# Rebuild the first-key one-hot in token-major layout in the dense gate stage

A Trainium2 kernel in Tile, reviewed for correctness before it was run.

## The reference

~~~python
import math
import jax, jax.numpy as jnp
from jax import lax
import numpy as np
D_MODEL = 1024
BATCH = 1
SEQ = 1024
DEPTH = 1
HEAD_DIM = 64
N_Q_HEADS = 8
N_KV_HEADS = 2
GROUP = N_Q_HEADS // N_KV_HEADS
ATTN_WIDTH = N_Q_HEADS * HEAD_DIM
KV_WIDTH = N_KV_HEADS * HEAD_DIM
WINDOW = 128
BLOCK = 128
ROT_DIM = HEAD_DIM // 4
ROPE_THETA = 500000.0
CONV_WIDTH = D_MODEL - ATTN_WIDTH
CONV_K = 3
PROJ_WIDTH = ATTN_WIDTH + 2 * KV_WIDTH + 3 * CONV_WIDTH
MIX_WIDTH = ATTN_WIDTH + CONV_WIDTH
N_KEYS = 128
N_EXPERTS = N_KEYS * N_KEYS
PEER_HEADS = 8
PEER_QDIM = 256
PEER_HALF = PEER_QDIM // 2
PEER_TOPK = 16
PEER_CHUNK = 128
DN_ALPHA = (2.0 * DEPTH) ** 0.25
DN_BETA = (8.0 * DEPTH) ** -0.25
LN_EPS = 1e-5
kernel_name = "hymba_swa_sink_shortconv_peer_deepnorm"
def layer_norm(x, g, b):
    xf = x.astype(jnp.float32)
    mu = jnp.mean(xf, axis=-1, keepdims=True)
    xc = xf - mu
    var = jnp.mean(xc * xc, axis=-1, keepdims=True)
    return (xc * lax.rsqrt(var + LN_EPS) * g + b).astype(x.dtype)
def rope_tables(positions, dtype):
    inv_freq = ROPE_THETA ** (-jnp.arange(0, ROT_DIM, 2, dtype=jnp.float32) / ROT_DIM)
    ang = positions.astype(jnp.float32)[..., None] * inv_freq
    return jnp.cos(ang)[:, :, None, :].astype(dtype), jnp.sin(ang)[:, :, None, :].astype(dtype)
def partial_rope(t, cos, sin):
    r1 = t[..., :ROT_DIM // 2]
    r2 = t[..., ROT_DIM // 2:ROT_DIM]
    return jnp.concatenate([r1 * cos - r2 * sin, r2 * cos + r1 * sin, t[..., ROT_DIM:]], axis=-1)
def sliding_window_attention_sinks(q, k, v, sinks):
    B, S = q.shape[0], q.shape[1]
    nb = S // BLOCK
    qb = q.reshape(B, nb, BLOCK, N_KV_HEADS, GROUP, HEAD_DIM)
    pad = ((0, 0), (BLOCK, 0), (0, 0), (0, 0))
    kp = jnp.pad(k, pad).reshape(B, nb + 1, BLOCK, N_KV_HEADS, HEAD_DIM)
    vp = jnp.pad(v, pad).reshape(B, nb + 1, BLOCK, N_KV_HEADS, HEAD_DIM)
    kc = jnp.concatenate([kp[:, :-1], kp[:, 1:]], axis=2)
    vc = jnp.concatenate([vp[:, :-1], vp[:, 1:]], axis=2)
    s = jnp.einsum('bnqhgd,bnkhd->bnhgqk', qb, kc).astype(jnp.float32) * (HEAD_DIM ** -0.5)
    qi = jnp.arange(BLOCK)[:, None]
    kj = jnp.arange(2 * BLOCK)[None, :]
    diff = qi + BLOCK - kj
    band = (diff >= 0) & (diff < WINDOW)
    key_abs = jnp.arange(nb)[:, None, None] * BLOCK + kj[None] - BLOCK
    mask = band[None] & (key_abs >= 0)
    s = jnp.where(mask[None, :, None, None], s, -jnp.inf)
    sink = sinks.astype(jnp.float32).reshape(N_KV_HEADS, GROUP)[None, None, :, :, None, None]
    m = jnp.maximum(jnp.max(s, axis=-1, keepdims=True), sink)
    p = jnp.exp(s - m)
    p = p / (jnp.sum(p, axis=-1, keepdims=True) + jnp.exp(sink - m))
    o = jnp.einsum('bnhgqk,bnkhd->bnqhgd', p.astype(v.dtype), vc)
    return o.reshape(B, S, ATTN_WIDTH)
def causal_depthwise_conv3(u, w):
    up = jnp.pad(u, ((0, 0), (CONV_K - 1, 0), (0, 0)))
    return up[:, :-2] * w[0] + up[:, 1:-1] * w[1] + up[:, 2:] * w[2]
def hybrid_mixer(h, cos, sin, w_in, b_in, attn_sinks, conv_w, w_out, b_out):
    B, S, _ = h.shape
    proj = h @ w_in + b_in
    o1 = ATTN_WIDTH
    o2 = o1 + KV_WIDTH
    o3 = o2 + KV_WIDTH
    o4 = o3 + CONV_WIDTH
    o5 = o4 + CONV_WIDTH
    q = proj[..., :o1].reshape(B, S, N_Q_HEADS, HEAD_DIM)
    k = proj[..., o1:o2].reshape(B, S, N_KV_HEADS, HEAD_DIM)
    v = proj[..., o2:o3].reshape(B, S, N_KV_HEADS, HEAD_DIM)
    gate_b = proj[..., o3:o4]
    gate_c = proj[..., o4:o5]
    xc = proj[..., o5:]
    q = partial_rope(q, cos, sin)
    k = partial_rope(k, cos, sin)
    y_attn = sliding_window_attention_sinks(q, k, v, attn_sinks)
    y_conv = gate_b * causal_depthwise_conv3(gate_c * xc, conv_w)
    y = jnp.concatenate([y_attn, y_conv], axis=-1)
    return y @ w_out + b_out
def peer_ffn(h, w_pq, sub_keys1, sub_keys2, u_experts, v_experts):
    B, S, D = h.shape
    T = B * S
    xt = h.reshape(T, D)
    q = (xt @ w_pq).reshape(T, PEER_HEADS, PEER_QDIM)
    s1 = jnp.einsum('thd,nd->thn', q[..., :PEER_HALF], sub_keys1)
    s2 = jnp.einsum('thd,nd->thn', q[..., PEER_HALF:], sub_keys2)
    v1, i1 = lax.top_k(s1, PEER_TOPK)
    v2, i2 = lax.top_k(s2, PEER_TOPK)
    cand = (v1[..., :, None] + v2[..., None, :]).reshape(T, PEER_HEADS, PEER_TOPK * PEER_TOPK)
    sc, pos = lax.top_k(cand, PEER_TOPK)
    e = (jnp.take_along_axis(i1, pos // PEER_TOPK, axis=-1) * N_KEYS
         + jnp.take_along_axis(i2, pos % PEER_TOPK, axis=-1))
    g = jax.nn.softmax(sc.astype(jnp.float32), axis=-1).astype(h.dtype)
    nc = T // PEER_CHUNK
    kk = PEER_HEADS * PEER_TOPK
    xs = xt.reshape(nc, PEER_CHUNK, D)
    es = e.reshape(nc, PEER_CHUNK, kk)
    gs = g.reshape(nc, PEER_CHUNK, kk)
    def chunk(args):
        xc, ec, gc = args
        u = jnp.take(u_experts, ec, axis=0)
        a = jax.nn.gelu(jnp.einsum('tkd,td->tk', u, xc), approximate=False)
        vv = jnp.take(v_experts, ec, axis=0)
        return jnp.einsum('tk,tkd->td', gc * a, vv)
    out = lax.map(chunk, (xs, es, gs))
    return out.reshape(B, S, D)
def setup_inputs(seed: int = 0) -> dict:
    key = jax.random.key(seed)
    ks = jax.random.split(key, 20)
    f32 = jnp.float32
    nrm = lambda k, shape, scale: jax.random.normal(k, shape, f32) * scale
    x = jax.random.normal(ks[0], (BATCH, SEQ, D_MODEL), f32)
    offs = jax.random.randint(ks[1], (BATCH, 1), 0, 1024, dtype=jnp.int32)
    positions = (jnp.arange(SEQ, dtype=jnp.int32)[None, :] + offs).astype(jnp.int32)
    return {
        "x": x,
        "positions": positions,
        "w_in": nrm(ks[2], (DEPTH, D_MODEL, PROJ_WIDTH), D_MODEL ** -0.5),
        "b_in": nrm(ks[3], (DEPTH, PROJ_WIDTH), 0.02),
        "attn_sinks": nrm(ks[4], (DEPTH, N_Q_HEADS), 0.5),
        "conv_w": nrm(ks[5], (DEPTH, CONV_K, CONV_WIDTH), CONV_K ** -0.5),
        "w_out": nrm(ks[6], (DEPTH, MIX_WIDTH, D_MODEL), MIX_WIDTH ** -0.5 * DN_BETA),
        "b_out": nrm(ks[7], (DEPTH, D_MODEL), 0.02),
        "ln1_g": 1.0 + nrm(ks[8], (DEPTH, D_MODEL), 0.02),
        "ln1_b": nrm(ks[9], (DEPTH, D_MODEL), 0.02),
        "w_pq": nrm(ks[10], (DEPTH, D_MODEL, PEER_HEADS * PEER_QDIM), D_MODEL ** -0.5),
        "sub_keys1": nrm(ks[11], (DEPTH, N_KEYS, PEER_HALF), PEER_HALF ** -0.5),
        "sub_keys2": nrm(ks[12], (DEPTH, N_KEYS, PEER_HALF), PEER_HALF ** -0.5),
        "u_experts": nrm(ks[13], (DEPTH, N_EXPERTS, D_MODEL), D_MODEL ** -0.5),
        "v_experts": nrm(ks[14], (DEPTH, N_EXPERTS, D_MODEL), (PEER_HEADS * PEER_TOPK) ** -0.5 * DN_BETA),
        "ln2_g": 1.0 + nrm(ks[15], (DEPTH, D_MODEL), 0.02),
        "ln2_b": nrm(ks[16], (DEPTH, D_MODEL), 0.02),
    }
def reference(x, positions, w_in, b_in, attn_sinks, conv_w, w_out, b_out, ln1_g, ln1_b,
              w_pq, sub_keys1, sub_keys2, u_experts, v_experts, ln2_g, ln2_b):
    cos, sin = rope_tables(positions, x.dtype)
    h = x
    for l in range(DEPTH):
        mix = hybrid_mixer(h, cos, sin, w_in[l], b_in[l], attn_sinks[l], conv_w[l], w_out[l], b_out[l])
        h = layer_norm(DN_ALPHA * h + mix, ln1_g[l], ln1_b[l])
        ff = peer_ffn(h, w_pq[l], sub_keys1[l], sub_keys2[l], u_experts[l], v_experts[l])
        h = layer_norm(DN_ALPHA * h + ff, ln2_g[l], ln2_b[l])
    return h
_drawn_inputs = setup_inputs
def setup_inputs(seed=0):
    import zlib
    import numpy as np
    out = dict(_drawn_inputs(seed))
    spreads = {}
    factors = {'b_in': 4.243,
     'attn_sinks': 8.0,
     'b_out': 3.563,
     'ln1_g': 2.957,
     'ln1_b': 2.812,
     'sub_keys1': 2.698,
     'sub_keys2': 2.703,
     'u_experts': 2.924,
     'ln2_g': 2.865,
     'ln2_b': 2.858}
    for name, (base, spread) in spreads.items():
        noise = np.random.default_rng([zlib.crc32(name.encode()), seed]).standard_normal(out[name].shape)
        drawn = base * np.exp(spread * noise) if base else spread * noise
        out[name] = __import__('jax').numpy.asarray(drawn.astype(out[name].dtype))
    for name, factor in factors.items():
        out[name] = (out[name] * factor).astype(out[name].dtype)
    return out
~~~

## The kernel before

This version passed the check below.

~~~python
import math
from contextlib import ExitStack
import numpy as np
import concourse.bacc as bacc
import concourse.bass as bass
import concourse.tile as tile
from concourse import mybir
from concourse.bass_utils import run_bass_kernel_spmd
from concourse.masks import make_identity
from concourse._compat import with_exitstack
F32 = mybir.dt.float32
F32R = mybir.dt.float32r
F16 = mybir.dt.float16
BF16 = mybir.dt.bfloat16
I32 = mybir.dt.int32
U32 = mybir.dt.uint32
AF = mybir.ActivationFunctionType
ALU = mybir.AluOpType
AX = mybir.AxisListType
PS = bass.MemoryType.PSUM
DR = bass.MemoryType.DRAM
P = 128
T = 1024
D = 1024
NJ = D // P
NB = T // P
HD = 64
NQH = 8
NH = 8
TOPK = 16
ROT = 16
ALPHA = 2.0 ** 0.25
EPS = 1e-5
NEG = -1.0e30
LOW = -3.0e38
MAGIC = 12582912.0
INV_FREQ = [float(np.float32(500000.0 ** (-i / ROT))) for i in range(0, ROT, 2)]
GROUPS = [[0, 1], [2, 3], [4, 5], [6, 7]]
DENSE = [0, 1, 2, 3, 4]
ROWS = [5, 6, 7]
D0 = DENSE[0]
ND = len(DENSE)
TD = ND * P
HALVES = [256, TD - 256] if TD > 512 else [TD]
NMAX = max(len(g) for g in GROUPS) * P
NC = 128
QUAD = 4
TG = 32
OT = 8
HB = 64
GSCALE = 2.0 ** 15
NGATHER = 4
TK = 6
ORDER = (0, 1)
AHEAD = 8
NW = 5
WIDTH = [TOPK // (a + 1) for a in range(TOPK)]
START = [sum(WIDTH[:a]) for a in range(TOPK)]
NCAND = sum(WIDTH)
def _pieces(value, bits, count):
    out = []
    for i in range(count - 1):
        m, e = math.frexp(value)
        p = math.ldexp(math.floor(m * 2 ** bits), e - bits)
        out.append(p)
        value -= p
    out.append(float(np.float32(value)))
    return out
@with_exitstack
def block_kernel(ctx: ExitStack, tc: tile.TileContext, d, out):
    nc = tc.nc
    act = nc.scalar.activation
    V = nc.vector
    G = nc.gpsimd
    const = ctx.enter_context(tc.tile_pool(name="const", bufs=1))
    dram = ctx.enter_context(tc.tile_pool(name="dram", bufs=1, space=DR))
    keep = ctx.enter_context(tc.tile_pool(name="keep", bufs=1))
    h1d = dram.tile([NB, P, D], F32, name="h1d")
    hTd = dram.tile([2, P, NJ, TD], F32, name="hTd")
    gd = dram.tile([TD // TG, P, NC, TG], F32, name="gd")
    ident = const.tile([P, P], F32, name="ident")
    make_identity(nc, ident)
    idx, gw, e12 = {}, {}, {}
    def layer_norm(o, src, par, small, sums=None):
        s = small.tile([P, 8], F32, name="lnst", bufs=2)
        junk = small.tile([P, D], F16, name="junk")
        if sums is None:
            act(junk, src, AF.Copy, accum_out=s[:, 0:1])
        else:
            V.tensor_reduce(s[:, 0:1], sums, axis=AX.X, op=ALU.add)
        V.tensor_scalar(s[:, 1:2], s[:, 0:1], -1.0 / D, None, op0=ALU.mult)
        act(junk, src, AF.Square, bias=s[:, 1:2], accum_out=s[:, 2:3])
        V.tensor_scalar(s[:, 3:4], s[:, 2:3], 1.0 / D, EPS, op0=ALU.mult, op1=ALU.add)
        act(s[:, 4:5], s[:, 3:4], AF.Sqrt)
        V.reciprocal(s[:, 5:6], s[:, 4:5])
        V.tensor_tensor(s[:, 6:7], s[:, 5:6], s[:, 5:6], op=ALU.mult)
        V.tensor_tensor(s[:, 6:7], s[:, 6:7], s[:, 3:4], op=ALU.mult)
        V.tensor_scalar(s[:, 6:7], s[:, 6:7], -0.5, 1.5, op0=ALU.mult, op1=ALU.add)
        V.tensor_tensor(s[:, 5:6], s[:, 5:6], s[:, 6:7], op=ALU.mult)
        V.scalar_tensor_tensor(o, src, s[:, 1:2], par[0], op0=ALU.add, op1=ALU.mult)
        V.scalar_tensor_tensor(o, o, s[:, 5:6], par[1], op0=ALU.mult, op1=ALU.add)
    def split(dh, dl, src, eng=nc.vector):
        act(dh, src, AF.Copy)
        eng.tensor_tensor(dl, src, dh.bitcast(F32), op=ALU.subtract)
    ln2d = d["lnp"].rearrange("(o a) e -> o a e", o=1)
    tk = ctx.enter_context(tc.tile_pool(name="tk", bufs=1))
    with ExitStack() as s1:
        p1 = s1.enter_context(tc.tile_pool(name="p1", bufs=1))
        gb = s1.enter_context(tc.tile_pool(name="gb", bufs=1))
        p2 = s1.enter_context(tc.tile_pool(name="p2", bufs=1))
        pk = s1.enter_context(tc.tile_pool(name="pk", bufs=2, space=PS))
        pm = s1.enter_context(tc.tile_pool(name="pm", bufs=2, space=PS))
        pt = s1.enter_context(tc.tile_pool(name="pt", bufs=2, space=PS))
        bias = p1.tile([P, 26], F32, name="bias")
        nc.sync.dma_start(bias, d["bias"])
        def topk16(vals, inds, src, scr, n):
            V.max(vals[:, 0:8], src)
            V.max_index(inds[:, 0:8], vals[:, 0:8], src)
            V.match_replace(scr[:, :n], vals[:, 0:8], src, LOW)
            V.max(vals[:, 8:16], scr[:, :n])
            V.max_index(inds[:, 8:16], vals[:, 8:16], scr[:, :n])
        def tree(m, o):
            V.tensor_tensor(m[:, :, 0:8], m[:, :, 0:8], m[:, :, 8:16], op=ALU.add)
            V.tensor_tensor(m[:, :, 0:4], m[:, :, 0:4], m[:, :, 4:8], op=ALU.add)
            V.tensor_tensor(m[:, :, 0:2], m[:, :, 0:2], m[:, :, 2:4], op=ALU.add)
            V.tensor_tensor(o, m[:, :, 0], m[:, :, 1], op=ALU.add)
        def gates_of_all(tb, e1, e2, g):
            f3 = gb.tile([P, 3, P], F32, name="f3")
            ei = gb.tile([P, P], I32, name="ei")
            V.tensor_copy(f3[:, 0], e1.rearrange("p h k -> p (h k)"))
            V.tensor_copy(ei, e2.rearrange("p h k -> p (h k)"))
            V.tensor_scalar(ei, ei, 7, None, op0=ALU.bitwise_and)
            V.tensor_copy(f3[:, 2], ei)
            V.tensor_tensor(f3[:, 1], e2.rearrange("p h k -> p (h k)"), f3[:, 2], op=ALU.subtract)
            tp = pk.tile([P, 4, P], F32, name="pk")
            for i in range(3):
                nc.tensor.transpose(tp[:, i], f3[:, i], ident)
            nc.tensor.transpose(tp[:, 3], g.rearrange("p h k -> p (h k)"), ident)
            iT = gb.tile([P, 5, P], F16, name="iT", bufs=2)
            act(iT[:, 0:3], tp[:, 0:3], AF.Copy)
            act(iT[:, 3], tp[:, 3], AF.Copy, scale=GSCALE)
            V.scalar_tensor_tensor(iT[:, 4], tp[:, 3], GSCALE, iT[:, 3], op0=ALU.mult, op1=ALU.subtract)
            def wide(o, i, n, step, t0):
                wshp = [P, n, HB // OT, OT]
                V.tensor_tensor(o.rearrange("p n (a t) -> p n a t", t=OT),
                                iT[:, i, t0:t0 + HB].rearrange("p (a t) -> p a t", t=OT)[:, None].to_broadcast(wshp),
                                keys[:, 0:n * step:step, None, :].to_broadcast(wshp), op=ALU.is_equal)
            shp = [P, P, OT]
            for t0 in range(0, P, TG):
                if t0 % HB == 0:
                    da = gb.tile([P, 16, HB], F16, name="da")
                    wide(da, 1, 16, 8, t0)
                    db = gb.tile([P, 3, 8, HB], F16, name="db")
                    wide(db[:, 0], 2, 8, 1, t0)
                    for i in (1, 2):
                        V.tensor_tensor(db[:, i], db[:, 0], iT[:, 2 + i, None, t0:t0 + HB].to_broadcast([P, 8, HB]),
                                        op=ALU.mult)
                st = [gb.tile([P, NC // 2, TG], F32, name="st", bufs=3) for _ in range(2)]
                for t1 in range(t0, t0 + TG, OT):
                    ts = slice(t1, t1 + OT)
                    td = slice(t1 % HB, t1 % HB + OT)
                    def mk(name):
                        return gb.tile(shp, F16, name=name, tag="hot", bufs=4)
                    o1, oh, ol = mk("o1"), mk("oh"), mk("ol")
                    V.tensor_tensor(o1, iT[:, 0, None, ts].to_broadcast(shp), keys, op=ALU.is_equal)
                    for o, i in ((oh, 1), (ol, 2)):
                        V.tensor_tensor(o.rearrange("p (a b) t -> p a b t", b=8),
                                        da[:, :, None, td].to_broadcast([P, 16, 8, OT]),
                                        db[:, i, None, :, td].to_broadcast([P, 16, 8, OT]), op=ALU.mult)
                    for t2 in range(0, OT, 4):
                        ps = pk.tile([P, 4, P], F32, name="pk")
                        for t in range(4):
                            nc.tensor.matmul(ps[:, t], oh[:, :, t2 + t], o1[:, :, t2 + t], start=True, stop=False)
                            nc.tensor.matmul(ps[:, t], ol[:, :, t2 + t], o1[:, :, t2 + t], start=False, stop=True)
                        tt = t1 - t0 + t2
                        for z in range(2):
                            act(st[z][:, :, tt:tt + 4].rearrange("p n t -> p t n"),
                                ps[:, :, z * 64:(z + 1) * 64], AF.Copy, scale=1.0 / GSCALE)
                    yield
                for z in range(2):
                    nc.sync.dma_start(gd[((tb - D0) * P + t0) // TG, :, z * 64:(z + 1) * 64], st[z])
        def product_keys(tb, v16, i16):
            cand = tk.tile([P, NH, NCAND], F32, name="cand")
            for a in range(8):
                w = WIDTH[a]
                V.tensor_tensor(cand[:, :, START[a]:START[a] + w], v16[:, 1, :, 0:w],
                                v16[:, 0, :, a:a + 1].to_broadcast([P, NH, w]), op=ALU.add)
            V.tensor_tensor(cand[:, :, START[8]:], v16[:, 0, :, 8:16],
                            v16[:, 1, :, 0:1].to_broadcast([P, NH, 8]), op=ALU.add)
            sc = tk.tile([P, NH, TOPK], F32, name="sc")
            pi = tk.tile([P, NH, TOPK], U32, name="pi")
            scr = tk.tile([P, P], F32, name="scr2", bufs=2)
            for h in range(NH):
                topk16(sc[:, h], pi[:, h], cand[:, h], scr, NCAND)
                if h % 2:
                    yield
            g = (keep if tb in ROWS else tk).tile([P, NH, TOPK], F32, name=f"g{tb}" if tb in ROWS else "g")
            V.tensor_tensor(g, sc, sc[:, :, 0:1].to_broadcast([P, NH, TOPK]), op=ALU.subtract)
            act(g, g, AF.Exp)
            gs = tk.tile([P, NH], F32, name="gs")
            V.tensor_reduce(gs, g, axis=AX.X, op=ALU.add)
            V.reciprocal(gs, gs)
            V.tensor_tensor(g, g, gs[:, :, None].to_broadcast([P, NH, TOPK]), op=ALU.mult)
            pf = tk.tile([P, NH, TOPK], F16, name="pf")
            V.tensor_copy(pf, pi)
            fi = tk.tile([P, 2, NH, TOPK], F16, name="fi")
            V.tensor_copy(fi, i16)
            df = tk.tile([P, 2, NH, TOPK], F16, name="df")
            V.tensor_copy(df[:, :, :, 0:1], fi[:, :, :, 0:1])
            V.tensor_tensor(df[:, :, :, 1:], fi[:, :, :, 1:], fi[:, :, :, :-1], op=ALU.subtract)
            e1 = tk.tile([P, NH, TOPK], F16, name="e1")
            e2 = tk.tile([P, NH, TOPK], F16, name="e2")
            HH = NH // 2
            for q in range(2):
                hs = slice(q * HH, (q + 1) * HH)
                shp = [P, HH, TOPK, TOPK]
                def mk(name):
                    return tk.tile(shp, F16, name=name, tag="dec", bufs=4)
                x1, x2 = mk("x1"), mk("x2")
                act(x1, df[:, 0, hs, :, None].to_broadcast(shp), AF.Copy)
                act(x2, df[:, 1, hs, :, None].to_broadcast(shp), AF.Copy)
                ge = mk("ge")
                V.tensor_tensor(ge, pf[:, hs, None, :].to_broadcast(shp), thr[:, None].to_broadcast(shp), op=ALU.is_ge)
                V.tensor_tensor(x1, x1, ge, op=ALU.mult)
                tree(x1, e1[:, hs])
                yield
                V.tensor_tensor(ge, ge, dst[:, None].to_broadcast(shp), op=ALU.mult)
                b = tk.tile([P, HH, TOPK], F16, name="b")
                tree(ge, b)
                V.tensor_tensor(b, pf[:, hs], b, op=ALU.subtract)
                yield
                g2 = mk("g2")
                V.tensor_tensor(g2, b[:, :, None, :].to_broadcast(shp), rnk[:, None].to_broadcast(shp), op=ALU.is_ge)
                V.tensor_tensor(x2, x2, g2, op=ALU.mult)
                tree(x2, e2[:, hs])
                yield
            e12[tb] = (e1, e2)
            gw[tb] = g
            if tb in ROWS:
                ef = tk.tile([P, NH, TOPK], F32, name="ef")
                V.scalar_tensor_tensor(ef, e1, 128.0, e2, op0=ALU.mult, op1=ALU.add)
                ix = keep.tile([P, NH * TOPK], I32, name=f"ix{tb}")
                V.tensor_copy(ix, ef.rearrange("p h k -> p (h k)"))
                idx[tb] = ix
            else:
                yield from gates_of_all(tb, e1, e2, g)
        NM = NMAX
        kT = p1.tile([P, 2, P + NM], F32, name="kT")
        utail = p1.tile([P, 4, 2], F32, name="utail")
        V.memset(utail, 0.0)
        vprev = None
        best = {}
        side = iter(())
        loads = []
        def weights(c):
            raw = p2.tile([P, NJ, P], F32, name="raw", tag="raw", bufs=4)
            loads.append(nc.sync.dma_start(raw, d["wall"][c]))
            wh = p2.tile([P, NJ, P], F32R, name="wh", bufs=2)
            wl = p2.tile([P, NJ, P], F32R, name="wl", bufs=2)
            split(wh, wl, raw, G)
            return wh, wl
        def project(c, mov, n, w=None):
            wh, wl = w or weights(c)
            ps = pm.tile([P, 512], F32, name="mm")
            mh, ml = mov
            for j in range(NJ):
                for i, (w, m) in enumerate(((wh, mh), (wh, ml), (wl, mh))):
                    nc.tensor.matmul(ps[:, :n], w[:, j], m[:, j, :n], start=(j == 0 and i == 0),
                                     stop=(j == NJ - 1 and i == 2))
            next(side, None)
            if c % 3:
                next(side, None)
            return ps
        def spans(gi):
            blocks = GROUPS[gi]
            return blocks, len(blocks), len(blocks) * P, blocks[0] * P
        def rows_in(gi):
            blocks, nb, n, t0 = spans(gi)
            first = weights(0)
            xh = p2.tile([P, NJ, NM], F32R, name="xh", tag="T", bufs=4)
            xl = p2.tile([P, NJ, NM], F32R, name="xl", tag="T", bufs=4)
            for j in range(0, NJ, 2):
                raw = p2.tile([P, 2, NM], F32, name="rawx", tag="raw", bufs=4)
                nc.sync.dma_start(raw[:, :, :n], d["xT"][:, j:j + 2, t0:t0 + n])
                split(xh[:, j:j + 2, :n], xl[:, j:j + 2, :n], raw[:, :, :n])
            qkv = p1.tile([P, nb, 768], F32, name="qkv", tag="qkv")
            for c in range(6):
                ps = project(c, (xh, xl), n, None if c else first)
                cT = p2.tile([P, NM], F32, name="cT", bufs=2)
                act(cT[:, :n], ps[:, :n], AF.Identity, bias=bias[:, c:c + 1])
                tp = pt.tile([P, 4, P], F32, name="tp")
                for b in range(nb):
                    nc.tensor.transpose(tp[:, b], cT[:, b * P:(b + 1) * P], ident)
                act(qkv[:, :, c * P:(c + 1) * P], tp[:, :nb], AF.Copy)
            return xh, xl, qkv
        def scores(gi, b, qkv):
            tb = GROUPS[gi][b]
            if b == 0 and gi:
                last = P * len(GROUPS[gi - 1])
                V.tensor_copy(kT[:, :, 0:P], kT[:, :, last:last + P])
            qk = qkv[:, b, 0:640].rearrange("p (h e) -> p h e", e=HD)
            ra = p1.tile([P, 10, ROT], F32, name="ra", bufs=2)
            rb = p1.tile([P, 10, ROT], F32, name="rb", bufs=2)
            V.tensor_tensor(ra, qk[:, :, 0:ROT], cs[:, tb:tb + 1].to_broadcast([P, 10, ROT]), op=ALU.mult)
            V.tensor_tensor(rb, qk[:, :, 0:ROT], sn[:, tb:tb + 1].to_broadcast([P, 10, ROT]), op=ALU.mult)
            V.tensor_tensor(qk[:, :, 0:8], ra[:, :, 0:8], rb[:, :, 8:16], op=ALU.subtract)
            V.tensor_tensor(qk[:, :, 8:16], ra[:, :, 8:16], rb[:, :, 0:8], op=ALU.add)
            kd = p1.tile([P, 2, 2, HD], F32, name="kd", bufs=2)
            V.tensor_copy(kd, qk[:, 8:10, None].to_broadcast([P, 2, 2, HD]))
            vn = p1.tile([P, P], F32, name="vn", bufs=3)
            V.tensor_copy(vn, qkv[:, b, 640:768])
            tp = pt.tile([P, 4, P], F32, name="tp")
            for c in range(4):
                nc.tensor.transpose(tp[:, c], qkv[:, b, c * P:(c + 1) * P], ident)
            qT = p1.tile([P, 4, P], F32, name="qT")
            act(qT, tp, AF.Copy, scale=HD ** -0.5)
            tp = pt.tile([P, 4, P], F32, name="tp")
            for c in range(2):
                nc.tensor.transpose(tp[:, c], kd[:, c].rearrange("p a e -> p (a e)"), ident)
            act(kT[:, :, (b + 1) * P:(b + 2) * P], tp[:, 0:2], AF.Copy)
            first = tb == 0
            k0 = P if first else 0
            nk = 2 * P - k0
            nm = p1.tile([P, NQH], F32, name="nm", bufs=2)
            den = p1.tile([P, NQH], F32, name="den", bufs=2)
            S = []
            for hp in range(2):
                s = p1.tile([P, 4, nk], F32, name="S", tag="t4k", bufs=TK)
                sp = [pm.tile([P, 2, 256], F32, name=f"sp{z}", tag="sp", bufs=2) for z in range(2)]
                for z in range(2):
                    nc.tensor.matmul(sp[z][:, :, :nk], identb, maskb[:, None, k0:].to_broadcast([P, 2, nk]),
                                     start=True, stop=False)
                for hh in range(2):
                    pr = 2 * hp + hh
                    for z in range(2):
                        zs = slice(z * HD, (z + 1) * HD)
                        nc.tensor.matmul(sp[z][:, hh, :nk], qT[zs, pr], kT[zs, pr // 2, b * P + k0:(b + 2) * P],
                                         start=False, stop=(hh == 1))
                h0 = 4 * hp
                for z in range(2):
                    V.tensor_reduce(nm[:, h0 + z:h0 + 4:2], sp[z][:, :, :nk], axis=AX.X, op=ALU.max, negate=True)
                V.tensor_tensor(nm[:, h0:h0 + 4], nm[:, h0:h0 + 4], nsinks[:, h0:h0 + 4], op=ALU.min)
                for z in range(2):
                    for hh in range(2):
                        h4 = 2 * hh + z
                        act(s[:, h4], sp[z][:, hh, :nk], AF.Exp, bias=nm[:, h0 + h4:h0 + h4 + 1],
                            accum_out=den[:, h0 + h4:h0 + h4 + 1])
                S.append(s)
            se = p1.tile([P, NQH], F32, name="se", bufs=2)
            V.tensor_tensor(se, sinks, nm, op=ALU.add)
            act(se, se, AF.Exp)
            V.tensor_tensor(den, den, se, op=ALU.add)
            V.reciprocal(den, den)
            return S, den, vn, k0, nk
        def values(b, y, S, den, vn, k0, nk):
            nonlocal vprev
            yh, yl = y
            po = pm.tile([P, NQH, HD], F32, name="po", tag="sp", bufs=2)
            for hp in range(2):
                pT = p1.tile([P, 4, nk], F32, name="pT", tag="t4k", bufs=TK)
                for hh in range(2):
                    tp = pt.tile([P, 2, nk], F32, name="tp")
                    for z in range(2):
                        for kk in range(0, nk, P):
                            nc.tensor.transpose(tp[:, z, kk:kk + P], S[hp][:, 2 * hh + z, kk:kk + P], ident)
                    act(pT[:, 2 * hh:2 * hh + 2], tp, AF.Copy)
                for h4 in range(4):
                    h = 4 * hp + h4
                    vs = slice((h // 4) * HD, (h // 4 + 1) * HD)
                    for kk in range(0, nk, P):
                        vt = vn if kk == nk - P else vprev
                        nc.tensor.matmul(po[:, h], pT[:, h4, kk:kk + P], vt[:, vs],
                                         start=(kk == 0), stop=(kk == nk - P))
            vprev = vn
            ya = p1.tile([P, NQH, HD], F32, name="ya")
            V.tensor_tensor(ya, po, den[:, :, None].to_broadcast([P, NQH, HD]), op=ALU.mult)
            tp = pt.tile([P, 4, P], F32, name="tp")
            for c in range(4):
                nc.tensor.transpose(tp[:, c], ya[:, 2 * c:2 * c + 2].rearrange("p a e -> p (a e)"), ident)
            split(yh[:, 0:4, b * P:(b + 1) * P], yl[:, 0:4, b * P:(b + 1) * P], tp)
        def conv(gi, c, x, y):
            blocks, nb, n, t0 = spans(gi)
            xh, xl = x
            yh, yl = y
            pc = project(10 + c, (xh, xl), n)
            gc = p2.tile([P, NM], F32, name="cT", bufs=2)
            act(gc[:, :n], pc[:, :n], AF.Identity, bias=bias[:, 10 + c:11 + c])
            px = project(14 + c, (xh, xl), n)
            u = p1.tile([P, NM + 2], F32, name="u")
            V.tensor_copy(u[:, 0:2], utail[:, c])
            V.scalar_tensor_tensor(u[:, 2:n + 2], px[:, :n], bias[:, 14 + c:15 + c], gc[:, :n],
                                   op0=ALU.add, op1=ALU.mult)
            V.tensor_copy(utail[:, c], u[:, n:n + 2])
            cv = p1.tile([P, NM], F32, name="cv")
            act(cv[:, :n], u[:, 0:n], AF.Copy, scale=convw[:, c, 0:1])
            for t in (1, 2):
                V.scalar_tensor_tensor(cv[:, :n], u[:, t:t + n], convw[:, c, t:t + 1], cv[:, :n],
                                       op0=ALU.mult, op1=ALU.add)
            pg = project(6 + c, (xh, xl), n)
            V.scalar_tensor_tensor(cv[:, :n], pg[:, :n], bias[:, 6 + c:7 + c], cv[:, :n],
                                   op0=ALU.add, op1=ALU.mult)
            split(yh[:, 4 + c, :n], yl[:, 4 + c, :n], cv[:, :n])
        def mixed(gi, y):
            blocks, nb, n, t0 = spans(gi)
            yh, yl = y
            r = p1.tile([P, nb, D], F32, name="r", tag="r")
            rsum = p1.tile([P, nb, 8], F32, name="rsum", bufs=2)
            with tc.issue_after(loads[-1].ins):
                nc.sync.dma_start(r, d["x"][t0:t0 + n].rearrange("(b p) e -> p b e", p=P))
            for c in range(8):
                ps = project(18 + c, (yh, yl), n)
                mT = p2.tile([P, NM], F32, name="cT", bufs=2)
                act(mT[:, :n], ps[:, :n], AF.Identity, bias=bias[:, 18 + c:19 + c])
                tp = pt.tile([P, 4, P], F32, name="tp")
                for b in range(nb):
                    nc.tensor.transpose(tp[:, b], mT[:, b * P:(b + 1) * P], ident)
                for b in range(nb):
                    rc = r[:, b, c * P:(c + 1) * P]
                    V.scalar_tensor_tensor(rc, rc, ALPHA, tp[:, b], op0=ALU.mult, op1=ALU.add,
                                           accum_out=rsum[:, b, c:c + 1])
            return r, rsum
        def normed(gi, r, rsum):
            blocks, nb, n, t0 = spans(gi)
            hh_ = p2.tile([P, NJ, NM], F32R, name="hh", tag="T", bufs=4)
            hl_ = p2.tile([P, NJ, NM], F32R, name="hl", tag="T", bufs=4)
            for b, tb in enumerate(blocks):
                layer_norm(r[:, b], r[:, b], (ln1[:, 0], ln1[:, 1]), p1, rsum[:, b])
                nc.sync.dma_start(h1d[tb], r[:, b])
                for q in range(2):
                    tp = pt.tile([P, 4, P], F32, name="tp")
                    for j in range(4):
                        nc.tensor.transpose(tp[:, j], r[:, b, (4 * q + j) * P:(4 * q + j + 1) * P], ident)
                    split(hh_[:, 4 * q:4 * q + 4, b * P:(b + 1) * P], hl_[:, 4 * q:4 * q + 4, b * P:(b + 1) * P], tp)
            lo, hi = [f(t for t in blocks if t in DENSE) if any(t in DENSE for t in blocks) else None
                      for f in (min, max)]
            if lo is not None:
                dsl = slice((lo - D0) * P, (hi + 1 - D0) * P)
                ssl = slice((lo - blocks[0]) * P, (hi + 1 - blocks[0]) * P)
                nc.sync.dma_start(hTd[0, :, :, dsl], hh_[:, :, ssl].bitcast(F32))
                nc.sync.dma_start(hTd[1, :, :, dsl], hl_[:, :, ssl].bitcast(F32))
            return hh_, hl_
        def keys_of(gi, h):
            blocks, nb, n, t0 = spans(gi)
            hh_, hl_ = h
            v16 = [tk.tile([P, 2, NH, TOPK], F32, name="v16", bufs=4) for b in range(nb)]
            i16 = [tk.tile([P, 2, NH, TOPK], U32, name="i16", bufs=4) for b in range(nb)]
            for c in range(16):
                ps = project(26 + c, (hh_, hl_), n)
                qq = p2.tile([P, NM], F32, name="cT", bufs=2)
                act(qq[:, :n], ps[:, :n], AF.Copy)
                sp = pt.tile([P, 4, P], F32, name="tp")
                for b in range(nb):
                    nc.tensor.matmul(sp[:, b], qq[:, b * P:(b + 1) * P], skT[:, c % 2], start=True, stop=True)
                for b in range(nb):
                    scr = tk.tile([P, P], F32, name="scr", bufs=2)
                    topk16(v16[b][:, c % 2, c // 2], i16[b][:, c % 2, c // 2], sp[:, b], scr, P)
            for b, tb in enumerate(blocks):
                best[tb] = (v16[b], i16[b])
        def chosen(gi):
            for tb in sorted(GROUPS[gi], key=lambda t: t in ROWS):
                yield from product_keys(tb, *best[tb])
        xin = rows_in(0)
        skT = const.tile([P, 2, P], F32, name="skT")
        nc.sync.dma_start(skT, d["skT"].rearrange("s p n -> p s n"))
        mask = p1.tile([P, 2 * P], F32, name="mask")
        G.memset(mask, 0.0)
        G.affine_select(out=mask, in_=mask, pattern=[[1, 2 * P]], compare_op=ALU.is_gt, fill=NEG,
                        base=0, channel_multiplier=-1)
        G.affine_select(out=mask, in_=mask, pattern=[[-1, 2 * P]], compare_op=ALU.is_ge, fill=NEG,
                        base=P, channel_multiplier=1)
        maskb = p1.tile([P, 2 * P], BF16, name="maskb")
        G.tensor_copy(maskb, mask)
        identb = p1.tile([P, P], BF16, name="identb")
        G.tensor_copy(identb, ident)
        convw = p1.tile([P, 4, 3], F32, name="convw")
        nc.sync.dma_start(convw, d["convw"])
        sinks = p1.tile([P, NQH], F32, name="sinks")
        nc.sync.dma_start(sinks, d["sinks"].to_broadcast([P, NQH]))
        nsinks = p1.tile([P, NQH], F32, name="nsinks")
        V.tensor_scalar(nsinks, sinks, -1.0, None, op0=ALU.mult)
        ln1 = p1.tile([P, 2, D], F32, name="ln1")
        nc.gpsimd.dma_start(ln1, d["lnp"].rearrange("(o a) e -> o a e", o=1)[:, 0:2].to_broadcast([P, 2, D]))
        thr = tk.tile([P, TOPK, TOPK], F16, name="thr")
        dst = tk.tile([P, TOPK, TOPK], F16, name="dst")
        rnk = tk.tile([P, TOPK, TOPK], F16, name="rnk")
        for r in range(TOPK):
            G.memset(thr[:, r], float(START[r]) if r else -1.0)
            G.memset(dst[:, r], float(START[r] - START[r - 1]) if r else 0.0)
            G.memset(rnk[:, r], float(r) if r else -1.0)
        keys = gb.tile([P, P, OT], F16, name="keys")
        G.iota(keys, pattern=[[1, P], [0, OT]], base=0, channel_multiplier=0,
               allow_small_or_imprecise_dtypes=True)
        cs = p1.tile([P, NB, ROT], F32, name="cs")
        sn = p1.tile([P, NB, ROT], F32, name="sn")
        posi = p1.tile([P, NB], I32, name="posi")
        nc.sync.dma_start(posi, d["pos"])
        posf = p1.tile([P, NB], F32, name="posf")
        V.tensor_copy(posf, posi)
        ang = p1.tile([P, NB, 8], F32, name="ang")
        for i, f in enumerate(INV_FREQ):
            V.tensor_scalar(ang[:, :, i], posf, f, None, op0=ALU.mult)
        n = p1.tile([P, NB, 8], F32, name="n")
        for scale, bits, count in ((4096.0, 7, 4), (1.0, 11, 3)):
            full = 2.0 * math.pi * scale
            V.tensor_scalar(n, ang, float(np.float32(1.0 / full)), MAGIC, op0=ALU.mult, op1=ALU.add)
            V.tensor_scalar(n, n, MAGIC, None, op0=ALU.subtract)
            for c in _pieces(full, bits, count):
                V.scalar_tensor_tensor(ang, n, -c, ang, op0=ALU.mult, op1=ALU.add)
        lim = float(np.nextafter(np.float32(math.pi), np.float32(0)))
        V.tensor_scalar(ang, ang, lim, -lim, op0=ALU.min, op1=ALU.max)
        act(sn[:, :, 0:8], ang, AF.Sin)
        V.tensor_scalar(n, ang, float(np.float32(math.pi / 2)), float(np.float32(2 * math.pi)),
                        op0=ALU.is_gt, op1=ALU.mult)
        V.tensor_scalar(ang, ang, float(np.float32(math.pi / 2)), None, op0=ALU.add)
        V.tensor_tensor(ang, ang, n, op=ALU.subtract)
        V.tensor_scalar(ang, ang, lim, -lim, op0=ALU.min, op1=ALU.max)
        act(cs[:, :, 0:8], ang, AF.Sin)
        V.tensor_copy(sn[:, :, 8:16], sn[:, :, 0:8])
        V.tensor_copy(cs[:, :, 8:16], cs[:, :, 0:8])
        for gi, blocks in enumerate(GROUPS):
            xh, xl, qkv = xin
            y = [p2.tile([P, NJ, NM], F32R, name=f"y{z}", tag="T", bufs=4) for z in range(2)]
            a = scores(gi, 0, qkv)
            conv(gi, 0, (xh, xl), y)
            b = scores(gi, 1, qkv)
            conv(gi, 1, (xh, xl), y)
            values(0, y, *a)
            conv(gi, 2, (xh, xl), y)
            values(1, y, *b)
            conv(gi, 3, (xh, xl), y)
            r, rsum = mixed(gi, y)
            if gi + 1 < len(GROUPS):
                xin = rows_in(gi + 1)
            h = normed(gi, r, rsum)
            keys_of(gi, h)
            for _ in side:
                pass
            side = chosen(gi)
    with ExitStack() as s2:
        gp = s2.enter_context(tc.tile_pool(name="gp", bufs=1, reuse_waits="tile"))
        pd = s2.enter_context(tc.tile_pool(name="pd", bufs=6, space=PS, reuse_waits="tile"))
        pg = s2.enter_context(tc.tile_pool(name="pg", bufs=1, space=PS, reuse_waits="tile"))
        dh = s2.enter_context(tc.tile_pool(name="dh", bufs=1, reuse_waits="tile"))
        dn = s2.enter_context(tc.tile_pool(name="dn", bufs=1, reuse_waits="tile"))
        lens = HALVES
        offs = [sum(lens[:i]) for i in range(len(lens))]
        hT = [dh.tile([P, NJ, TD], F32R, name=f"hT{z}") for z in range(2)]
        for j in range(NJ):
            for z in range(2):
                with tc.issue_after(loads[j - NJ].ins), tc.high_priority():
                    nc.sync.dma_start(hT[z][:, j].bitcast(F32), hTd[z, :, j])
        accT = None
        def second_norm(tb, src):
            par = []
            for i in (2, 3):
                p = gp.tile([P, D], F32, name="ln2", tag="t4k", bufs=NGATHER)
                G.dma_start(p, ln2d[:, i:i + 1].to_broadcast([P, 1, D]).rearrange("p a e -> p (a e)"))
                par.append(p)
            o = gp.tile([P, D], F32, name="o", tag="t4k", bufs=NGATHER)
            layer_norm(o, src, par, gp)
            G.dma_start(out[tb * P:(tb + 1) * P], o)
        W = {}
        gq = {}
        def up(c):
            q = c // QUAD
            raw = dn.tile([P, NJ, P], F32, name="uraw", tag="raw", bufs=4)
            nc.sync.dma_start(raw, d["uT"][c])
            uh = dn.tile([P, NJ, P], F32R, name="uh", tag="uh", bufs=2)
            ul = dn.tile([P, NJ, P], F32R, name="ul", tag="ul", bufs=2)
            split(uh, ul, raw)
            ps = [pd.tile([P, 512], F32, name="pd") for _ in lens]
            for j in range(NJ):
                for k, (w, z) in enumerate(((uh, 0), (uh, 1), (ul, 0))):
                    for i, n in enumerate(lens):
                        nc.tensor.matmul(ps[i][:, :n], w[:, j], hT[z][:, j, offs[i]:offs[i] + n], start=(j == 0 and k == 0),
                                         stop=(j == NJ - 1 and k == 2))
            if q not in gq:
                gq[q] = dn.tile([P, TD // TG, QUAD, TG], F32, name="gq", bufs=2)
                nc.sync.dma_start(gq[q], gd[:, :, q * QUAD:(q + 1) * QUAD].rearrange("a p c t -> p a c t"))
            ge = dn.tile([P, TD], F32, name="ge", bufs=2)
            for i, n in enumerate(lens):
                act(ge[:, offs[i]:offs[i] + n], ps[i][:, :n], AF.Gelu)
            V.tensor_tensor(ge.rearrange("p (a t) -> p a t", t=TG), ge.rearrange("p (a t) -> p a t", t=TG),
                            gq[q][:, :, c % QUAD], op=ALU.mult)
            wh = dn.tile([P, TD], F32R, name="Wh", bufs=NW)
            wl = dn.tile([P, TD], F32R, name="Wl", bufs=NW)
            split(wh, wl, ge)
            W[c] = (wh, wl)
        def values_of(q, jj, tags=("vh", "vl")):
            raw = dn.tile([P, 2, QUAD, P], F32, name="vraw", tag="raw", bufs=4)
            nc.sync.dma_start(raw, d["vL"][q, jj])
            vh = dn.tile([P, 2, QUAD, P], F32R, name="vh", tag=tags[0], bufs=2)
            vl = dn.tile([P, 2, QUAD, P], F32R, name="vl", tag=tags[1], bufs=2)
            split(vh, vl, raw, G)
            return vh, vl
        def add(q, j, v, halves):
            nonlocal accT
            if accT is None:
                accT = dn.tile([P, NJ, TD], F32, name="accT")
            vh, vl = v
            ps = {i: pd.tile([P, 512], F32, name="pd") for i in halves}
            for k in range(QUAD):
                wh, wl = W[q * QUAD + k]
                for p, (vv, w) in enumerate(((vh, wh), (vh, wl), (vl, wh))):
                    for i in halves:
                        n = lens[i]
                        nc.tensor.matmul(ps[i][:, :n], vv[:, j % 2, k], w[:, offs[i]:offs[i] + n],
                                         start=(k == 0 and p == 0), stop=(k == QUAD - 1 and p == 2))
            for i in halves:
                n = lens[i]
                o = accT[:, j, offs[i]:offs[i] + n]
                if q == 0:
                    act(o, ps[i][:, :n], AF.Copy)
                else:
                    V.tensor_tensor(o, o, ps[i][:, :n], op=ALU.add)
        def down(q, jj):
            v = values_of(q, jj)
            for j in (2 * jj, 2 * jj + 1):
                add(q, j, v, range(len(lens)))
        def finish(b):
            h1 = dn.tile([P, D], F32, name="h1f", tag="raw", bufs=4)
            nc.sync.dma_start(h1, h1d[DENSE[b]])
            sums = gp.tile([P, 2], F32, name="sums", bufs=2)
            for z in range(2):
                tp = pd.tile([P, 4, P], F32, name="pd")
                for j in range(4):
                    nc.tensor.transpose(tp[:, j], accT[:, 4 * z + j, b * P:(b + 1) * P], ident)
                hz = h1[:, z * 512:(z + 1) * 512]
                V.scalar_tensor_tensor(hz, hz, ALPHA, tp.rearrange("p a e -> p (a e)"), op0=ALU.mult, op1=ALU.add,
                                       accum_out=sums[:, z:z + 1])
            layer_norm(h1, h1, par, gp, sums)
            nc.sync.dma_start(out[DENSE[b] * P:(DENSE[b] + 1) * P], h1)
        def gathered(tb):
            g = gw[tb].rearrange("p h k -> p (h k)")
            h1 = gp.tile([P, D], F32, name="h1", tag="t4k", bufs=NGATHER)
            G.dma_start(h1, h1d[tb])
            h1p = pg.tile([P, D], F32, name="pg")
            act(h1p, h1, AF.Copy)
            a = gp.tile([P, P], F32, name="a", bufs=2)
            for k in range(P):
                row = gp.tile([P, D], F32, name="row", tag="t4k", bufs=NGATHER)
                G.indirect_dma_start(out=row, out_offset=None, in_=d["u"],
                                     in_offset=bass.IndirectOffsetOnAxis(ap=idx[tb][:, k:k + 1], axis=0))
                V.scalar_tensor_tensor(row, row, 1.0, h1p, op0=ALU.mult, op1=ALU.mult, accum_out=a[:, k:k + 1])
                yield
            act(a, a, AF.Gelu)
            V.tensor_tensor(a, a, g, op=ALU.mult)
            acc = pg.tile([P, D], F32, name="pg")
            h1 = gp.tile([P, D], F32, name="h1", tag="t4k", bufs=NGATHER)
            G.dma_start(h1, h1d[tb])
            act(acc, h1, AF.Copy, scale=ALPHA)
            for k in range(P):
                row = gp.tile([P, D], F32, name="row", tag="t4k", bufs=NGATHER)
                G.indirect_dma_start(out=row, out_offset=None, in_=d["v"],
                                     in_offset=bass.IndirectOffsetOnAxis(ap=idx[tb][:, k:k + 1], axis=0))
                V.scalar_tensor_tensor(acc, row, a[:, k:k + 1], acc, op0=ALU.mult, op1=ALU.add)
                yield
            second_norm(tb, acc)
        def all_gathered():
            for tb in ROWS:
                yield from gathered(tb)
        steps = all_gathered()
        total = 2 * P * len(ROWS)
        units = NC + NC // QUAD * 4
        done = 0
        def advance(u):
            nonlocal done
            while done < min(total, AHEAD + (total - AHEAD) * u * 10 // (9 * units)):
                next(steps, None)
                done += 1
        unit = 0
        last = NC // QUAD - 1
        for q in range(last + 1):
            seq = [(up, q * QUAD)]
            if q:
                seq += [(down, q - 1, jj) for jj in range(4)]
            seq += [(up, q * QUAD + i) for i in range(1, QUAD)]
            for f, *args in seq:
                f(*args)
                next(side, None)
                unit += 1
                advance(unit)
        vs = [values_of(last, jj, ("vh", "vl") if jj < 2 else ("uh", "ul")) for jj in range(4)]
        for _ in steps:
            pass
        par = []
        for i in (2, 3):
            p = gp.tile([P, D], F32, name="ln2", tag="t4k", bufs=NGATHER)
            nc.sync.dma_start(p, ln2d[:, i:i + 1].to_broadcast([P, 1, D]).rearrange("p a e -> p (a e)"))
            par.append(p)
        for i in ORDER:
            for j in range(NJ):
                add(last, j, vs[j // 2], [i])
            for b in range(offs[i] // P, (offs[i] + lens[i]) // P):
                finish(b)
def lay_out(i):
    def m(name):
        return np.asarray(i[name])
    f = np.ascontiguousarray
    x = m("x")[0]
    w = np.concatenate([m("w_in")[0], m("w_out")[0], m("w_pq")[0]], axis=1)
    nch = w.shape[1] // P
    return {
        "x": f(x),
        "xT": f(x.T.reshape(NJ, P, T).transpose(1, 0, 2)),
        "pos": f(m("positions")[0].reshape(NB, P).T),
        "wall": f(w.reshape(NJ, P, nch, P).transpose(2, 1, 0, 3)),
        "bias": f(np.concatenate([m("b_in")[0], m("b_out")[0]]).reshape(26, P).T),
        "sinks": f(m("attn_sinks")),
        "convw": f(m("conv_w")[0].reshape(3, 4, P).transpose(2, 1, 0)),
        "lnp": f(np.stack([m("ln1_g")[0], m("ln1_b")[0], m("ln2_g")[0], m("ln2_b")[0]])),
        "skT": f(np.stack([m("sub_keys1")[0].T, m("sub_keys2")[0].T])),
        "u": f(m("u_experts")[0]),
        "v": f(m("v_experts")[0]),
        "uT": f(m("u_experts")[0].reshape(NC, P, NJ, P).transpose(0, 3, 2, 1)),
        "vL": f(m("v_experts")[0].reshape(NC // QUAD, QUAD, P, NJ // 2, 2, P).transpose(0, 3, 2, 4, 1, 5)),
    }
def kernel(**inputs):
    nc = bacc.Bacc("TRN2", target_bir_lowering=False, num_devices=1)
    arrays = {f"in_{k}": a for k, a in lay_out(inputs).items()}
    d = {k[3:]: nc.dram_tensor(k, a.shape, mybir.dt.from_np(a.dtype), kind="ExternalInput").ap()
         for k, a in arrays.items()}
    out = nc.dram_tensor("out_0_dram", (T, D), F32, kind="ExternalOutput").ap()
    with tile.TileContext(nc, schedule_with_timeline_sim=True) as tc:
        block_kernel(tc, d, out)
    r = run_bass_kernel_spmd(nc, [arrays], core_ids=[0])
    return r.results[0]["out_0_dram"].reshape(1, T, D)
~~~

## The change

The gate builder compares each token's first-key index with all 128 key numbers to form the one-hot `o1`, which the gate matmuls use as the moving operand. The change stores `o1` as `[P, OT, P]`, so each matmul reads 128 contiguous fp16 values instead of a strided column. ScalarE first replicates the indices eight times into `i1w`, and a key-number vector `row` replaces `keys` in this compare, so both inputs have unit innermost step and VectorE can use its packed 16-bit mode.

~~~diff
--- before.py
+++ after.py
@@ -139,14 +139,17 @@
             iT = gb.tile([P, 5, P], F16, name="iT", bufs=2)
             act(iT[:, 0:3], tp[:, 0:3], AF.Copy)
             act(iT[:, 3], tp[:, 3], AF.Copy, scale=GSCALE)
             V.scalar_tensor_tensor(iT[:, 4], tp[:, 3], GSCALE, iT[:, 3], op0=ALU.mult, op1=ALU.subtract)
+            i1w = gb.tile([P, P, OT], F16, name="i1w")
+            act(i1w, tp[:, 0, :, None].to_broadcast([P, P, OT]), AF.Copy)
             def wide(o, i, n, step, t0):
                 wshp = [P, n, HB // OT, OT]
                 V.tensor_tensor(o.rearrange("p n (a t) -> p n a t", t=OT),
                                 iT[:, i, t0:t0 + HB].rearrange("p (a t) -> p a t", t=OT)[:, None].to_broadcast(wshp),
                                 keys[:, 0:n * step:step, None, :].to_broadcast(wshp), op=ALU.is_equal)
             shp = [P, P, OT]
+            shr = [P, OT, P // OT, OT]
             for t0 in range(0, P, TG):
                 if t0 % HB == 0:
                     da = gb.tile([P, 16, HB], F16, name="da")
                     wide(da, 1, 16, 8, t0)
@@ -160,19 +163,23 @@
                     ts = slice(t1, t1 + OT)
                     td = slice(t1 % HB, t1 % HB + OT)
                     def mk(name):
                         return gb.tile(shp, F16, name=name, tag="hot", bufs=4)
-                    o1, oh, ol = mk("o1"), mk("oh"), mk("ol")
-                    V.tensor_tensor(o1, iT[:, 0, None, ts].to_broadcast(shp), keys, op=ALU.is_equal)
+                    o1 = gb.tile([P, OT, P], F16, name="o1", tag="hot", bufs=4)
+                    oh, ol = mk("oh"), mk("ol")
+                    V.tensor_tensor(o1.rearrange("p t (a b) -> p t a b", b=OT),
+                                    i1w[:, ts, None, :].to_broadcast(shr),
+                                    row.rearrange("p (a b) -> p a b", b=OT)[:, None].to_broadcast(shr),
+                                    op=ALU.is_equal)
                     for o, i in ((oh, 1), (ol, 2)):
                         V.tensor_tensor(o.rearrange("p (a b) t -> p a b t", b=8),
                                         da[:, :, None, td].to_broadcast([P, 16, 8, OT]),
                                         db[:, i, None, :, td].to_broadcast([P, 16, 8, OT]), op=ALU.mult)
                     for t2 in range(0, OT, 4):
                         ps = pk.tile([P, 4, P], F32, name="pk")
                         for t in range(4):
-                            nc.tensor.matmul(ps[:, t], oh[:, :, t2 + t], o1[:, :, t2 + t], start=True, stop=False)
-                            nc.tensor.matmul(ps[:, t], ol[:, :, t2 + t], o1[:, :, t2 + t], start=False, stop=True)
+                            nc.tensor.matmul(ps[:, t], oh[:, :, t2 + t], o1[:, t2 + t], start=True, stop=False)
+                            nc.tensor.matmul(ps[:, t], ol[:, :, t2 + t], o1[:, t2 + t], start=False, stop=True)
                         tt = t1 - t0 + t2
                         for z in range(2):
                             act(st[z][:, :, tt:tt + 4].rearrange("p n t -> p t n"),
                                 ps[:, :, z * 64:(z + 1) * 64], AF.Copy, scale=1.0 / GSCALE)
@@ -489,8 +496,10 @@
             G.memset(rnk[:, r], float(r) if r else -1.0)
         keys = gb.tile([P, P, OT], F16, name="keys")
         G.iota(keys, pattern=[[1, P], [0, OT]], base=0, channel_multiplier=0,
                allow_small_or_imprecise_dtypes=True)
+        row = gb.tile([P, P], F16, name="keyrow")
+        G.iota(row, pattern=[[1, P]], base=0, channel_multiplier=0, allow_small_or_imprecise_dtypes=True)
         cs = p1.tile([P, NB, ROT], F32, name="cs")
         sn = p1.tile([P, NB, ROT], F32, name="sn")
         posi = p1.tile([P, NB], I32, name="posi")
         nc.sync.dma_start(posi, d["pos"])
~~~

## The check

The check is the build for the chip, then a run in the instruction-level simulator with its race detector on. The run must end, and the outputs must be finite and agree with the reference within bounds. The ways it can end:

A. it passes
B. a data race: two accesses to the same memory (SBUF, PSUM or DRAM) that nothing orders, a PSUM bank conflict among them
C. a semaphore race: a wait that different increments can meet, or an increment or clear that is not ordered with a wait and can change what the wait sees
D. deadlock or hang: instructions wait on each other for ever, whether the build finds the cycle, the simulator stops, or the run times out
E. NaN or inf turns up in an output or on the way
F. wrong values: finite, but they differ from the reference by more than the check allows
G. a read of memory that was never written or still holds another tile's data, or an access out of bounds
H. the build refuses the kernel: no space, an operand or instruction that the hardware rules do not allow, or a check of the builder such as low-precision accumulation
I. the chip stops the program with an error

## The review, before the run

**Layout and values.** `i1w[:, ts, None, :]` has shape [128, 8, 1, 8] and expands to `shr` = [128, 8, 16, 8]. `row` viewed as (16, 8) expands over tokens to the same shape. The output view is `o1.rearrange("p t (a b) -> p t a b", b=OT)`. Element (slot, t, 8a+b) is therefore `index[slot, t] == 8a+b`, the old `o1` transposed. The matmuls follow with `o1[:, t2 + t]`, so `ps[:, t]` keeps its meaning. Indices 0..127 are exact in fp16. Safe.

**Operand rules.** The compare has three free dimensions, as the existing `oh`/`ol` multiply does. The ScalarE read of `tp[:, 0, :, None].to_broadcast(...)` is an fp32 PSUM read of 1024 elements with a zero innermost step. ScalarE may read PSUM, and `df` is already broadcast into an activation this way. The output is fp16 in SBUF, so no narrow PSUM write appears. Safe.

**Ordering.** `i1w` has one buffer, written once per dense block by ScalarE and read by 16 VectorE compares. The next block's write waits for those reads, which the generator emits earlier, so there is no cycle. `tp` gains one reader and its slot release depends on it. `hot` still takes three tiles per trip from four slots, and `[P, OT, P]` fp16 is the same 2048 bytes. `row` is filled by `G.iota` before any `gates_of_all` runs. The `row` inside `gathered` is a local of that generator and does not rebind it. Safe.

**SBUF space: the place that deserves the least trust.** `i1w` adds 128·8·2 = 2048 bytes per partition and `keyrow` adds 256. Both sit in `gb`, which is open together with `p1`, `p2`, `tk`, `keep` and `const`. Bytes per partition, with small tiles rounded to 32:

- `const`: `ident` 512 and `skT` 1024, giving 1536.
- `keep`: three `g` and three `ix` tiles of 512, giving 3072.
- `tk`: `dec` 8192, `v16` 4096, `i16` 4096, `cand` 1600 (NCAND = 50), `scr` and `scr2` 2048, the three tables 1536, the rest 4000, giving 25568.
- `p1`: `t4k` 6·4096 = 24576, `r` 8192, `ln1` 8192, `qkv` 6144, `kT` 3072, `ra`/`rb` 2560, 2048 each for `kd`, `qT`, `ya` and `junk`, `vn` 1536, `u` 1056, 1024 each for `cv`, `mask` and `cs`/`sn`, the rest 2016, giving 68608.
- `p2`: `raw` 16384, `wh`/`wl` 16384, `T` 32768, `cT` 2048, giving 67584.
- `gb` before: `st` 24576, `hot` 8192, `db` 3072, `iT` 2560, `da` 2048, `keys` 2048, `f3` 1536, `ei` 512, giving 44544.

The old total is 210912. The Trainium skill's SBUF page gives 224 KiB active less 16 KiB of DMA-descriptor scratch, which is 212992 bytes. The old kernel had about 2080 bytes spare. The change needs 2304, so the new total is 213216, about 224 bytes too many. Without the 32-byte rounding it is 213152, still 160 too many.

Nothing is given back. `keys` stays because `wide` still reads it, and no `bufs` count is lowered. The second stage totals about 211552, which also fits just under 212992 and agrees with a limit near that figure.

The doubt is whether the limit is exactly 208 KiB. The margin is narrow, but any extra reserved constants would only make it worse.

**PSUM.** `pk`, `pm` (tags `mm` and `sp`) and `pt` take 2 + 4 + 2 = 8 banks, unchanged. Accumulation groups are still started and stopped per `ps[:, t]` in order.

Chances: A 17%, B 1%, C 0.5%, D 1.5%, E 0.5%, F 1%, G 1%, H 77%, I 0.5%.

Forecast: H

## The result

The version was refused by the build.

~~~text
ValueError: Not enough space for pool "p2" with 66 kb per partition, max_allocated=0 in MemoryType.SB. There was 65.625 kb per partition left
  Pool allocated at kernel.py:110
  line 734, in kernel: block_kernel(tc, d, out)
~~~

## The repair

A later version passed the same check. Against the failing version:

~~~diff
--- before.py
+++ after.py
@@ -81,9 +81,9 @@
     ident = const.tile([P, P], F32, name="ident")
     make_identity(nc, ident)
     idx, gw, e12 = {}, {}, {}
-    def layer_norm(o, src, par, small, sums=None):
+    def layer_norm(o, src, par, small, sums=None, spare=None):
         s = small.tile([P, 8], F32, name="lnst", bufs=2)
-        junk = small.tile([P, D], F16, name="junk")
+        junk = spare() if spare else small.tile([P, D], F16, name="junk")
         if sums is None:
             act(junk, src, AF.Copy, accum_out=s[:, 0:1])
         else:
@@ -431,7 +431,8 @@
             hh_ = p2.tile([P, NJ, NM], F32R, name="hh", tag="T", bufs=4)
             hl_ = p2.tile([P, NJ, NM], F32R, name="hl", tag="T", bufs=4)
             for b, tb in enumerate(blocks):
-                layer_norm(r[:, b], r[:, b], (ln1[:, 0], ln1[:, 1]), p1, rsum[:, b])
+                layer_norm(r[:, b], r[:, b], (ln1[:, 0], ln1[:, 1]), p1, rsum[:, b],
+                           lambda: gb.tile([P, D], F16, name="junk", tag="hot", bufs=4))
                 nc.sync.dma_start(h1d[tb], r[:, b])
                 for q in range(2):
                     tp = pt.tile([P, 4, P], F32, name="tp")
~~~

## Which parts matter

Each of these was run through the same check:

- only the part of the repair at lines 84 to 86 (from `def layer_norm(o, src, par, small, sums=None):`) of the failing version: was refused by the build, as before

## Why

The fault is one of space. Two new tiles enter pool `gb`, and nothing in the change makes room for them:

- `i1w = gb.tile([P, P, OT], F16, name="i1w")` takes 128·8·2 = 2048 bytes per partition.
- `row = gb.tile([P, P], F16, name="keyrow")` takes 128·2 = 256 bytes.

The re-laid `o1` keeps its size of 2048 bytes and its tag `hot`, so it is neutral. `keys` must stay because `wide` still reads it.

In the first stage `const`, `keep`, `tk`, `p1`, `gb` and `p2` are open together. `p2` is the last SBUF pool opened there. The extra bytes in `gb` therefore show up as a shortage for `p2`, which the change does not touch.

The message gives the numbers. `p2` needs 66 kb, which is 67584 bytes: `raw` 16384, `wh` and `wl` 16384, `T` 32768 and `cT` 2048. There were 65.625 kb left, which is 67200 bytes. The shortage is 384 bytes. Without the 2304 new bytes there would have been 1920 bytes to spare, which agrees with the earlier version building.

The repair takes back 2048 bytes. `junk` in `layer_norm` is `[P, D]` fp16, 2048 bytes, and in the first stage it came from `p1`. Two edits move it:

- `junk = spare() if spare else small.tile([P, D], F16, name="junk")`, with `spare=None` in the signature, lets a caller supply the tile.
- `normed` passes `lambda: gb.tile([P, D], F16, name="junk", tag="hot", bufs=4)`. The tile has exactly the size of a `hot` slot, so `gb` does not grow, and `p1` no longer holds a `junk` at all.

The shortage of 384 bytes becomes a surplus of 1664. The whole footprint is smaller, so this is a cure and not a silenced check.

The run of the part decides which edits matter. With only the signature and the `junk` line the build still refused, because no caller passes `spare` and `junk` stays in `p1`. The call in `normed` is what frees the space. That edit alone would pass a sixth argument to a function that takes five (not run).

The sharing loses no data, and the content of `junk` is never read. In `normed`, `sums` is given, so `junk` is only the output of the `Square` activation, whose useful result is `accum_out`. Each generator step emits all matmuls that read its `o1`, `oh` and `ol` before it yields. When `normed` asks for a slot, the readers that must release it already stand earlier in the code.

The other two calls of `layer_norm`, in `second_norm` and `finish`, use `gp` without `spare` and do not change.

The evidence does not settle the exact total the builder offers. By the itemised sums the other pools hold 145632 bytes, which with 67200 left makes 212832. That is 160 below 208 KiB, and nothing shown says what those bytes are. Nor does any run show what the change or the repair does to the running time.

## On a chip

The build stops first, so no program reaches a chip. The limit is not only a checker's rule: the Trainium skill's page "SBUF — State Buffer" gives about 208 KiB usable per partition on trn2, after 16 KiB of the 224 KiB go to DMA-descriptor scratch. What a program placed 384 bytes past the builder's limit, about 224 bytes past 208 KiB by the itemised sums, would overwrite is not shown.

## The review in hindsight

The review was right, in cause and in letter. The deciding step was to add up every pool open in the first stage instead of weighing the new tiles alone, and to ask what was given back: "Nothing is given back. `keys` stays because `wide` still reads it, and no `bufs` count is lowered."

Its figure for `p2`, 67584 bytes, is exactly the tool's 66 kb.

Its shortage of "about 224 bytes" differs from the tool's 384, and its old spare of "about 2080 bytes" from 1920. Both differ by the same 160 bytes, so the doubt lies in the limit or in something reserved outside the listed tiles. The review allowed for this: "any extra reserved constants would only make it worse". The sign of the result was therefore safer than its size.

It also closed the doubts over layout, operands and ordering with lines of code; the later version that passed keeps all of those edits.

## What to carry to other kernels

When a change adds a tile to a kernel that nearly fills SBUF, sum the bytes per partition over every pool open at the same time, times `bufs` for each tag, and compare the total with about 208 KiB. The error may name a pool that the change never touched, since a pool opened after the grown one can meet the shortage, as `p2` did here. To win space, look for scratch whose content is never read and give it a slot of equal size under an existing tag. Check that the readers which must release the shared slot stand earlier in the code than the new request. Check also that the caller really asks for the shared slot: an optional parameter alone frees nothing.
